# A change to a kernel

A Trainium2 kernel in raw Bass. Each change is traced through the code before it is run; then its result is given, and at the end why.

## The inputs

From the reference program:

~~~python
D_MODEL = 1024
BATCH = 1
SEQ = 1024
DEPTH = 1
GRID_W = 64
EPS = 1e-6
D_MIX = D_MODEL
NA_HEAD_DIM = 64
NA_WIDTH = D_MIX // 2
NA_HEADS = NA_WIDTH // NA_HEAD_DIM
NA_KH = 8
NA_KW = 16
DN_HEAD_DIM = 128
DN_WIDTH = D_MIX - NA_WIDTH
DN_HEADS = DN_WIDTH // DN_HEAD_DIM
DN_CONV = 5
DN_CHUNK = 64
IN_SIZES = (NA_WIDTH,) * 4 + (DN_WIDTH,) * 4 + (DN_HEADS,) * 4
D_IN = sum(IN_SIZES)
MIX_WIDTH = D_MODEL
FNET_WIDTH = MIX_WIDTH // 2
FNET_GROUPS = 4
FNET_GROUP_DIM = FNET_WIDTH // FNET_GROUPS
HEAD_DIM = 64
N_Q_HEADS = (MIX_WIDTH - FNET_WIDTH) // HEAD_DIM
N_KV_HEADS = 2
GQA_GROUP = N_Q_HEADS // N_KV_HEADS
ATTN_WIDTH = N_Q_HEADS * HEAD_DIM
KV_WIDTH = N_KV_HEADS * HEAD_DIM
IN_WIDTH = FNET_WIDTH + ATTN_WIDTH + 2 * KV_WIDTH
D_FF = 2752
AXIS_DIM = HEAD_DIM // 2
ROPE_THETA = 10000.0
Q_BLOCK = 128
_drawn_inputs = setup_inputs
def setup_inputs(seed=0):
    out = dict(first_inputs(seed))
    for name, value in second_inputs(seed + 1).items():
        if name != "x":
            out[name + "_2"] = value
    return out
def setup_inputs(seed=0):
    import zlib
    import numpy as np
    out = dict(_drawn_inputs(seed))
    spreads = {}
    factors = {'norm_w': 4.018,
     'qk_gain_q': 8.0,
     'qk_gain_k': 8.0,
     'rpb': 24.357,
     'dn_norm_w': 6.159,
     'ffn1_norm_2': 2.84,
     'mix_norm_2': 2.731,
     'fnet_b_2': 40.096,
     'q_norm_2': 8.0,
     'k_norm_2': 8.0,
     'ffn2_norm_2': 10.456}
    for name, (base, spread) in spreads.items():
        noise = np.random.default_rng([zlib.crc32(name.encode()), seed]).standard_normal(out[name].shape)
        drawn = base * np.exp(spread * noise) if base else spread * noise
        out[name] = __import__('jax').numpy.asarray(drawn.astype(out[name].dtype))
    for name, factor in factors.items():
        out[name] = (out[name] * factor).astype(out[name].dtype)
    return out
~~~

## The kernel

This version passes the check below. Parts that the changes do not touch are left out, as marked.

~~~python
import itertools
import numpy as np
from contextlib import ExitStack
L = 1024
D = 1024
KC = D // 128
FF = 2752
FT = 22
GROUPS = [4, 4, 4, 4, 3, 3]
EPS = 1e-6
N_INPROJ = 33
NEG = -1.0e30
# ... lines 13 to 25 left out
class Sig:
    def __init__(self, sem, step=1):
        self.sem, self.step, self.n, self.value, self.counting = sem, step, [0], {}, True
    def up(self, key):
        self.n[0] += self.step
        if self.counting:
            assert key not in self.value, key
            self.value[key] = self.n[0]
        return self.sem, self.step
    def note(self, key):
        self.value[key] = self.n[0]
# ... lines 37 to 42 left out
class Hand:
    def __init__(self, e):
        self.e, self.seen = e, {}
    def wait_ge(self, sig, key):
        if self.e is None:
            return
        v = sig.value[key]
        if v > self.seen.get(id(sig.n), 0):
            self.e.wait_ge(sig.sem, v)
            self.seen[id(sig.n)] = v
# ... lines 53 to 58 left out
class Ring:
    def __init__(self, bufs):
        self.bufs, self.at = bufs, {}
        self.again()
    def again(self):
        self.i, self.until = 0, [[] for _ in self.bufs]
    def take(self, key, until):
        i = self.i
        self.i = (i + 1) % len(self.bufs)
        before, self.until[i], self.at[key] = self.until[i], until, i
        return self.bufs[i], before
    def __getitem__(self, key):
        return self.bufs[self.at[key]]
def build(nc, A):
    import concourse.bass as bass
    from concourse import mybir
    F = mybir.dt.float32
# ... lines 76 to 78 left out
    AX = mybir.AxisListType.X
    MUL, ADD, SUB, MAX = ALU.mult, ALU.add, ALU.subtract, ALU.max
    cols, ncst = const_columns()
    top = ExitStack()
# ... lines 83 to 87 left out
    def kinds(name, n):
        s = sig(name)
        more = [s.kind() for _ in range(n - 1)]
        sigs.extend(more)
        return [s] + more
    def dma(name, n=None):
        if n is None:
            return sig("d_" + name, 16)
        return [sig(f"d_{name}{i}", 16) for i in range(n)]
# ... lines 97 to 101 left out
    def sb(stack, shape, dt=F):
        made[0] += 1
        return stack.enter_context(nc.sbuf_tensor(f"t{made[0]}", shape, dt))
# ... lines 105 to 111 left out
    ps = top.enter_context(nc.psum_tensor("ps", [128, 8, 512], F))
    slot = lambda s: ps[:, 2 * s:2 * s + 2, :].rearrange("p a n -> p (a n)")
    cst = sb(top, [128, ncst])
    C = lambda n, i=0, w=1: cst[:, cols[n][0] + i:cols[n][0] + i + w]
    nh = sb(top, [128, 46])
    NH = lambda n, i=0: nh[:, cols[n][0] + i:cols[n][0] + i + 1]
    IDENT = C("ident", 0, 128)
# ... lines 119 to 121 left out
    X = sb(top, [128, KC, L])
    NR, NS, AHEAD = 4, 3, 2
    NW = A["wts"].shape[0]
# ... lines 125 to 130 left out
    beta, G, eg, ed, neg, egl = (sb(gates, [128, 8, 8]) for _ in range(6))
    gt = sb(gates, [128, 8, 64])
    pre = ExitStack()
    na_tab = sb(pre, [128, 23 * 64])
    I_ = Tiles()
    with ExitStack() as st:
        I_.raw, I_.sp = weight_buffers(st)
        I_.H, I_.Lo = sb(st, [128, KC, L], R), sb(st, [128, KC, L], R)
# ... lines 139 to 155 stand in the diff
    D_ = Tiles()
    with ExitStack() as st:
        D_.dm = sb(st, [128, 4, 128])
        D_.R, D_.X, D_.Y, D_.D = ([[sb(st, [128, L]) for _ in range(2)] for _ in range(4)] for _ in range(4))
        D_.k, D_.vt = ([sb(st, [128, L]) for _ in range(4)] for _ in range(2))
        D_.var = [sb(st, [128, 24]) for _ in range(4)]
    gates.close()
    B_ = Tiles()
    bb = ExitStack()
    B_.raw, B_.sp = weight_buffers(bb)
    B_.acc, B_.sq, B_.rs = (sb(bb, [128, L]) for _ in range(3))
    pair = ExitStack()
    B_.H, B_.Lo = sb(pair, [128, KC, L], R), sb(pair, [128, KC, L], R)
# ... lines 169 to 183 left out
    B_.gq = sb(bb, [128, 4, L])
    Q_ = Tiles()
    with ExitStack() as st:
        Q_.cs = sb(st, [128, 2, L])
        Q_.rp = sb(st, [128, 128])
        Q_.big = [B_.acc, B_.sq, B_.rs]
        Q_.raw = sb(st, [128, L])
        Q_.KV = [sb(st, [128, L], R) for _ in range(2)]
        Q_.V = tuple(sb(st, [128, 8, 2, 128], R) for _ in range(2))
        Q_.Q = [tuple(sb(st, [128, L], R) for _ in range(2)) for _ in range(2)]
# ... lines 194 to 200 stand in the diff
        with ExitStack() as s2:
            B2.tmp = [sb(s2, [128, L]) for _ in range(4)]
        F2 = Tiles()
        with ExitStack() as s2:
# ... lines 205 to 208 left out
    def mm3(e, out, a, b, start, stop):
        (ah, al), (bh, bl) = a, b
        e.matmul(out, ah, bh, start=start, stop=False)
        e.matmul(out, ah, bl, start=False, stop=False)
        return e.matmul(out, al, bh, start=False, stop=stop)
    halves = [slice(0, 512), slice(512, 1024)]
    tok = [slice(128 * t, 128 * t + 128) for t in range(8)]
    table = [None]
    def act(e, out, in_, fn, scale=1.0, bias=None):
        if fn in (ACT.Exp, ACT.Ln) and table[0] != "lnexp":
            table[0] = "lnexp"
            e.preload_act_table_set("natural_log_exp_and_others")
        elif fn == ACT.Silu:
            table[0] = "silu"
        if bias is None:
            return e.activation(out, in_, fn, scale=scale)
        return e.activation(out, in_, fn, scale=scale, bias=bias)
    def ts(e, out, a, s1, s2, op0, op1=None):
        if op1 is None:
            return e.tensor_scalar(out, a, s1, None, op0)
        return e.tensor_scalar(out, a, s1, s2, op0, op1)
# ... lines 230 to 236 left out
        for s, key in also:
# ... lines 238 to 247 left out
    def sp_weights(e, w, n):
        if n >= NR and n - NR >= (0 if n < N_INPROJ else N_INPROJ):
            w.wait_ge(w_lo, n - NR)
        e.dma_start(bufs_of(n).raw[n % NR][:], A["wts"][n]).then_inc(*w_load[n % NR].up(n))
    def act_weights(e, w, n):
# ... lines 253 to 255 left out
        T = bufs_of(n)
        act(e, T.sp[n % NS][0][:], T.raw[n % NR][:], ACT.Copy).then_inc(*w_hi.up(n))
    def pool_weights(e, w, n):
        w.wait_ge(w_hi, n)
        T = bufs_of(n)
        hi, lo = T.sp[n % NS]
        e.tensor_tensor(lo[:], T.raw[n % NR][:], hi[:].bitcast(F), SUB).then_inc(*w_lo.up(n))
    def weights_of(n):
        hi, lo = bufs_of(n).sp[n % NS]
        return hi, lo
    def pe_half(e, w, n, out, half, H, Lo, ready, order=tuple(range(KC))):
        hi, lo = weights_of(n)
        w.wait_ge(w_lo, n)
        for i, k in enumerate(order):
            for s, key in ready(k):
                w.wait_ge(s, key)
            a = tok[k]
            m = mm3(e, out[:, halves[half]], (hi[:, a], lo[:, a]), (H[:, k, halves[half]], Lo[:, k, halves[half]]),
                    i == 0, i == KC - 1)
        return m
# ... lines 276 to 282 stand in the diff
                   else "dq" if row < 20 else "dk" if row < 24 else "dv" if row < 28 else "silu")
    kind_of = lambda n: kind.get(n, "")
    normed = lambda n: kind_of(n) in ("norm", "dq", "dk")
    conved = lambda n: kind_of(n) in ("dq", "dk", "dv")
# ... lines 287 to 294 left out
    def pe_inproj(e, w):
# ... lines 296 to 300 left out
        def turn(n, src, size):
            buf, before = aside.take(("turn", n), [(p_tk, n)] if n else [(p_gd, "gt")])
# ... lines 303 to 310 left out
        for n in steps_in:
            if n < N_INPROJ:
                if n >= 3:
                    w.wait_ge(p_y, n - 3)
                ready = lambda k: [(p_hi, k), (p_lo, k)]
                m = pe_half(e, w, n, slot(n % 3), 0, I_.H, I_.Lo, ready)
            if n == 0:
                buf, before = aside.take("x", [(p_var, "x")])
                factor(buf, before)
            if normed(n - 2):
                buf, before = aside.take(("sum", n - 2), [(p_var, n - 2)])
# ... lines 322 to 334 left out
            if n == 3:
                buf, before = aside.take("cum", [(p_gd, "ed")])
# ... lines 337 to 344 left out
            if n == 4:
                buf, before = aside.take("rows", [(p_gd, "rows")])
# ... lines 347 to 359 left out
    def dve_inproj(e, w):
# ... lines 361 to 417 left out
        for n in steps_in:
# ... lines 419 to 427 left out
            if 0 <= m < N_INPROJ:
# ... lines 429 to 441 left out
                if conved(m):
# ... lines 443 to 445 left out
                    before = [b for b in range(m) if conved(b)]
# ... lines 447 to 464 left out
                e.tensor_copy(I_.rows[:], slot(3)[0:64, 0:128]).then_inc(*p_gd.up("rows"))
    def act_inproj(e, w):
# ... lines 467 to 497 left out
        last = last_tk = None
        for n in steps_in:
# ... lines 500 to 512 left out
            if normed(m):
# ... lines 514 to 519 left out
                last = m
            m = n - 2
            if normed(m):
                row = IN_ORDER[m]
                scale, eps = {"norm": (1.0, "eps64") if row < 4 else (1.0 / 64, "eps"), "dq": (128.0, "eps128"),
                              "dk": (1.0, "eps")}[kind_of(m)]
                before = [b for b in range(m) if normed(b)]
# ... lines 527 to 550 left out
    def sp_inproj(e, w):
# ... lines 552 to 557 left out
        for n in steps_in:
# ... lines 559 to 578 left out
            if n == 4:
                w.wait_ge(p_gd, "rows")
                for t in range(8):
                    e.dma_start(grow_d[:, 128 * t:128 * t + 128], I_.rows[8 * t:8 * t + 8, :]).then_inc(
                        *row_store[1].up(t))
            if n == 20:
                w.wait_ge(p_lo, KC - 1)
                w.wait_ge(p_sq, KC - 1)
                for i in range(4):
                    sp_na_input(e, w, 0, i)
                e.dma_start(N_.tab[0][:], A["rpb"][0]).then_inc(*tab_load[0].up(0))
    tile_of = {row: n for n, row in enumerate(IN_ORDER)}
    def sp_na_input(e, w, c, i):
# ... lines 592 to 660 stand in the diff
        kk = (u.k0 - u.base) // 128 + c0 // 128
        n = (min(u.nk, c0 + 512) - c0) // 128
        if n:
# ... lines 664 to 775 stand in the diff
                                                   (na_one, u.c % 2)]
    def na_places(c, x):
        q, k, v, z = N_.raws[c % 2]
        qh, ql, kh, kl = N_.QK[c % 2]
# ... lines 780 to 783 left out
        two = lambda V: V[:].rearrange("p t j (h n) -> p t (j h) n", h=2)[:, :, 0:4:3, :]
        return v.rearrange("p (t j n) -> p t j n", t=8, j=2), two(N_.V[c % 2][0]), two(N_.V[c % 2][1])
    def pe_na(e, w):
        pe_attention(e, w, NA, na_operands, lambda i: None)
    def act_na(e, w):
        def prep(i):
            for c, x in na_prep.get(i, []):
# ... lines 791 to 797 stand in the diff
            for v, z in zip(values_of_head_pair(VH), values_of_head_pair(VL)):
                act(e, v, N_.one[:], ACT.Copy)
                m = act(e, z, N_.zero[:], ACT.Copy)
            m.then_inc(*na_one.up(i))
# ... lines 802 to 840 stand in the diff
    h_load = {n: dma("h" + n, 4) for n in ("k", "vt")}
    q_load, kt_load, z_load, dq_load = dma("dq"), dma("dkt", 3), dma("dz", 2), dma("dq2", 4)
    grow_load, brow_load = dma("grow", 2), dma("brow", 2)
    mask_load, gath, rb_load, wb_store, scat = dma("dm"), dma("gath"), dma("rb"), dma("wb"), dma("scat")
# ... lines 845 to 875 left out
    def pe_delta(e, w):
        def place(r, key, until):
            p, before = r.take(key, until)
# ... lines 879 to 1006 left out
                e.tensor_tensor(D_.R[h][d][:], slots_d["kk", h], D_.R[h][d][:], MUL).then_inc(*d_mt.up((h, d)))
# ... lines 1008 to 1112 left out
        for _ in blocks(0):
# ... lines 1114 to 1122 left out
        for _ in inverse:
# ... lines 1124 to 1309 left out
    W_DFT, W_TAB, W_FNET, W_OUT2, W_FFN2 = W_IN2 + 10, W_IN2 + 11, W_IN2 + 19, W_IN2 + 20, W_IN2 + 28
    def pe_slot(w, key, until):
        p, before = slots.take(key, until)
# ... lines 1313 to 1321 left out
    def pe_tile(e, w, n, T, ready, until, factor=None, order=tuple(range(KC))):
# ... lines 1323 to 1344 left out
        for s, key in ready:
# ... lines 1346 to 1364 left out
        for s, key in ready:
# ... lines 1366 to 1376 left out
        def __init__(self, name, first, T, order, src, stage):
            self.name, self.first, self.T, self.order, self.src, self.stage = name, first, T, order, src, stage
# ... lines 1379 to 1383 left out
        ready = lambda k: [(lo_by(k), (P.name, k))]
# ... lines 1385 to 1433 left out
        def __init__(self, name, first, T, F, stage, after):
            self.name, self.T, self.F, self.stage, self.after = name, T, F, stage, after
            self.plan, self.n_of, self.group_of, self.end_of = [], [], [], []
            self.n, self.i = first, 0
            self.gate_ups(GROUPS[0])
            for g in range(len(GROUPS)):
                if g + 1 < len(GROUPS):
                    self.gate_ups(1)
                self.plan.append(("down", g, self.n))
                self.n += 4
                self.end_of.append(self.n - 1)
                if g + 1 < len(GROUPS):
                    self.gate_ups(GROUPS[g + 1] - 1)
            self.last_up = self.n_of[-1] + 1
            self.group_of = [g for g, k in enumerate(GROUPS) for _ in range(k)]
            self.first_of = [sum(GROUPS[:g]) for g in range(len(GROUPS))]
# ... lines 1450 to 1563 left out
    def pe_mix2(e, w):
        for m in range(10):
            pe_tile(e, w, W_IN2 + m, B_, ready_of("mixn"), [(b_ev, W_IN2 + m)], factor="mixn" if m == 0 else None)
        hi, lo = weights_of(W_DFT)
# ... lines 1568 to 1584 left out
        for t in range(8):
            hi, lo = weights_of(W_TAB + t)
# ... lines 1587 to 1593 left out
        hi, lo = weights_of(W_FNET)
# ... lines 1595 to 1632 left out
    def dve_mix2(e, w):
        for m in range(10):
# ... lines 1635 to 1640 left out
            if m < 4:
                w.wait_ge(m_hi, m)
                e.tensor_tensor(M_.UL[:, m, :], M_.tmp[m % 3][:], M_.UH[:, m, :].bitcast(F),
                                SUB).then_inc(*m_lo.up(m))
        phase_end(e, w, "dve", "mix2a", q2_store, who=("act", "dve", "pool"), also=[(w_used, W_DFT - 1)])
        for t in range(8):
            w.wait_ge(t_hi, t)
            e.tensor_tensor(flat_t(TL, t), slots["t", t], flat_t(TH, t).bitcast(F), SUB).then_inc(*t_lo.up(t))
        for g in range(4):
# ... lines 1650 to 1653 left out
            e.tensor_tensor(y[:, 0:512], M_.cs[g % 2][:], p[:, 512:1024], SUB).then_inc(*g_sub.up(g))
            e.tensor_tensor(y[:, 1023:512:-1], M_.cs[g % 2][:, 1:512], p[:, 513:1024], ADD).then_inc(*g_add.up(g))
            w.wait_ge(t_y5, 0)
            e.tensor_copy(y[:, 512:513], M_.y5[:, 2 * g:2 * g + 1]).then_inc(*g_mid.up(g))
        for g in range(4):
# ... lines 1659 to 1661 left out
            ts(e, y[:], slots["m", g], C("fb", g), None, ADD).then_inc(*g_out.up(g))
    def pool_mix2(e, w):
# ... lines 1664 to 1668 left out
        for g in range(4):
            w.wait_ge(g_hi, g)
            e.tensor_tensor(M_.UL[:, g, :], M_.yb[g % 2][:], M_.UH[:, g, :].bitcast(F), SUB).then_inc(*g_lo.up(g))
    def sp_mix2(e, w):
        for m in range(10):
            sp_next(e, w, W_IN2 + m)
            if m >= 4:
                w.wait_ge(b_ev, W_IN2 + m)
# ... lines 1677 to 1689 stand in the diff
    q_var, q_f0, q_f1, q_n, q_sin, q_add, v_fill, v_lo = kinds("q_dve", 8)
    q_cos, q_lo = kinds("q_pool", 2)
    class Normed:
        def __init__(self, c):
            self.c = c
            self.sq, self.var, self.n = Q_.big0 if c == "k" else Q_.big
            self.raw, self.load = {"k": (Q_.first[0], (first_load[0], 0)), 0: (Q_.first[2], (first_load[2], 2))}.get(
                c, (Q_.raw, (raw_load, c)))
            self.hi, self.lo = Q_.KV if c == "k" else Q_.Q[c % 2]
            self.gain, self.eps, self.scale = ("kn", "eps", 1.0 / 64) if c == "k" else ("qn", "eps64", 1.0)
            self.prev = None if c == "k" else c - 1 if c else None
# ... lines 1701 to 1703 left out
    def gq_place(w, key, until):
        p, before = GQ.sring.take(key, until)
# ... lines 1706 to 1723 left out
    def act_norm(e, w, N, step):
        c = N.c
        if step == 0:
# ... lines 1727 to 1731 left out
            act(e, N.sq[:], N.raw[:], ACT.Square).then_inc(*q_sq.up(c))
        elif step == 2:
            w.wait_ge(q_var, c)
            act(e, N.n[:], N.var[:], ACT.Ln, scale=N.scale, bias=C(N.eps)).then_inc(*q_ln.up(c))
        elif step == 3:
            w.wait_ge(q_ln, c)
            act(e, N.sq[:], N.n[:], ACT.Exp, scale=-0.5).then_inc(*q_rs.up(c))
        elif step == 4:
            w.wait_ge(q_rs, c)
            act(e, N.n[:], N.sq[:], ACT.Square, scale=float(np.sqrt(N.scale))).then_inc(*q_rs2.up(c))
# ... lines 1742 to 1748 stand in the diff
        if step == 1:
            if N.prev is not None:
                w.wait_ge(q_lo, N.prev)
            elif c == 0:
                w.wait_ge(v_one, 0)
            w.wait_ge(q_sum, c)
            e.tensor_copy(N.var[:], GQ.sring["sum", c]).then_inc(*q_var.up(c))
        elif step == 5:
            w.wait_ge(q_rs2, c)
            w.wait_ge(q_var, c)
            e.scalar_tensor_tensor(N.n[:], N.var[:], EPS * 64, N.n[:], ADD, MUL).then_inc(*q_f0.up(c))
        elif step == 6:
            w.wait_ge(q_f0, c)
            e.scalar_tensor_tensor(N.sq[:], N.n[:], -3.0, N.sq[:], ADD, MUL).then_inc(*q_f1.up(c))
        elif step == 7:
            w.wait_ge(q_f1, c)
            e.scalar_tensor_tensor(N.n[:], N.raw[:], NH(N.gain), N.sq[:], MUL, MUL).then_inc(*q_n.up(c))
        elif step == 8:
            w.wait_ge(q_rot, c)
            w.wait_ge(rope_load[0], 0)
            e.tensor_tensor(N.sq[:], GQ.sring["rot", c], sin, MUL).then_inc(*q_sin.up(c))
        elif step == 9:
            w.wait_ge(q_sin, c)
            w.wait_ge(q_cos, c)
            e.tensor_tensor(N.n[:], N.var[:], N.sq[:], ADD).then_inc(*q_add.up(c))
    def pool_norm(e, w, N, step):
# ... lines 1775 to 1779 left out
        elif step == 10:
            w.wait_ge(q_hi, c)
            e.tensor_tensor(N.lo[:], N.n[:], N.hi[:].bitcast(F), SUB).then_inc(*q_lo.up(c))
    def first_norms(e, w, norm, values):
        two = [Normed("k"), Normed(0)]
        for s in range(11):
            for N in two:
                norm(e, w, N, s)
            if s == 0:
                values()
    def norms_between(e, w, norm):
# ... lines 1791 to 1798 stand in the diff
    def pe_gqa(e, w):
        def values():
            p = gq_place(w, "v", [(v_lo, 0)])
            w.wait_ge(first_load[1], 1)
            for t in tok:
                m = e.transpose(p[:, t], Q_.first[1][:, t], IDENT)
            m.then_inc(*v_turn.up(0))
# ... lines 1806 to 1808 left out
    def act_gqa(e, w):
        def values():
            w.wait_ge(v_turn, 0)
            p = GQ.sring["v"].rearrange("p (t f) -> p t f", t=8)
            for j in range(2):
                m = act(e, Q_.V[0][:, :, j, v_cols[j]], p[:, :, v_cols[j]], ACT.Copy)
            m.then_inc(*v_hi.up(0))
# ... lines 1816 to 1824 left out
    def dve_gqa(e, w):
        def values():
            w.wait_ge(v_hi, 0)
            p = GQ.sring["v"].rearrange("p (t f) -> p t f", t=8)
            for j in range(2):
                m = e.tensor_tensor(Q_.V[1][:, :, j, v_cols[j]], p[:, :, v_cols[j]],
                                    Q_.V[0][:, :, j, v_cols[j]].bitcast(F), SUB)
            m.then_inc(*v_lo.up(0))
        e.memset(Q_.big[0][:, 0:512], 1.0)
# ... lines 1834 to 1845 stand in the diff
            e.dma_start(Q_.first[n][:], pj[n]).then_inc(*first_load[n].up(n))
        e.dma_start(Q_.cs[:], A["rope"]).then_inc(*rope_load[0].up(0))
        e.dma_start(Q_.rp[:], A["rperm"]).then_inc(*rope_load[1].up(0))
        for c in range(1, 4):
            if c > 1:
                w.wait_ge(q_n, c - 1)
            e.dma_start(Q_.raw[:], pj[2 + c]).then_inc(*raw_load.up(c))
# ... lines 1853 to 1866 left out
    def sp_final(e, w):
        for k in range(KC):
            w.wait_ge(f_out, k)
            e.dma_start(A["out"][k], B2.fo[k % 4][:]).then_inc(*fo_store[k % 4].up(k))
# ... lines 1871 to 1951 left out
    def sp_all(e, w):
        e.dma_start(cst[:], A["cst"]).then_inc(*consts.up(0))
# ... lines 1954 to 1961 left out
        for i, k in enumerate(OUT1.order):
            w.wait_ge(lo_by(k), (OUT1.name, k))
            e.dma_start(X[:, k, :], A["xT"][k]).then_inc(*reload_in[k].up("again"))
# ... lines 1965 to 1968 left out
        phase_end(e, w, None, "ffn1", **ffn_end(FFN1))
        sp_mix2(e, w)
        phase_end(e, w, None, "mix2", yb_store)
        sp_gqa(e, w)
# ... lines 1973 to 1979 stand in the diff
    with top:
        block = top.enter_context(nc.Block())
        for e, program in ((Idle(), pe_all), (Idle(), act_all), (Idle(), dve_all), (Idle(), pool_all), (Idle(), sp_all)):
            table[0] = None
# ... lines 1984 to 2007 left out
def _layout(inputs):
    f = np.float32
    I = {k: np.asarray(v) for k, v in inputs.items()}
# ... lines 2011 to 2015 left out
    for name, src in (("norm1", I["norm_w"][0]), ("ffn1", I["ffn1_norm_2"]), ("mixn", I["mix_norm_2"]),
                      ("ffn2", I["ffn2_norm_2"]), ("fin", I["final_norm_2"])):
        put(name, src.reshape(8, 128).T)
    two = lambda a: np.concatenate([a, a])[:, None]
# ... lines 2020 to 2057 left out
        for g_, nk in enumerate(GROUPS):
# ... lines 2059 to 2081 left out
    tab = np.concatenate([np.cos(ang) * sc, np.sin(ang) * sc], 1).astype(f).reshape(8, 128, 1024)
# ... lines 2083 to 2089 left out
    rpb = I["rpb"][0]
    c, kc = np.arange(64), np.arange(64)
    lo = np.clip(c - 8, 0, 48)
# ... lines 2093 to 2111 left out
    tok = np.arange(L)
# ... lines 2113 to 2124 left out
    return dict(xT=np.ascontiguousarray(I["x"][0].T).reshape(8, 128, L), cst=cst, wts=wts,
                rpb=tabs.reshape(8, 128, 23 * 64), dmask=dm, rope=rope, rperm=rp, alt=alt)
def kernel(**inputs):
# ... lines 2128 to 2131 left out
    arrays, A = {}, {}
    for name, a in _layout(inputs).items():
        a = np.ascontiguousarray(a)
        arrays[f"in_{name}_dram"] = a
        A[name] = nc.dram_tensor(f"in_{name}_dram", a.shape, _mybir.dt.from_np(a.dtype), kind="ExternalInput").ap()
# ... lines 2137 to 2140 left out
~~~

## The check

Each version is built for the chip and then run in the instruction-level simulator with its race detector on. The run must end, and the outputs must be finite and agree with the reference within bounds. A version can fail by a data race, a semaphore race, a deadlock, NaN or inf, wrong values, a read of memory that it has not written, or a refusal by the build. The simulator fills memory that was never written with NaN and refuses most reads of bytes that still belong to an earlier tile.

## Change 1, to the kernel above

~~~diff
--- before.py
+++ after.py
@@ -139,17 +139,17 @@
         I_.ev = [sb(st, [128, L + 4]) for _ in range(4)]
         I_.cv, I_.t1, I_.t2, I_.t3, I_.rf, I_.tk, I_.rs = (sb(st, [128, L]) for _ in range(7))
         I_.nA, I_.rows = sb(st, [64, 1]), sb(st, [64, 128])
-    def attention_buffers(st, T, pair_keys):
-        T.P = [sb(st, [128, L]) for _ in range(2)]
+    def attention_buffers(st, T, pair_keys, more=()):
+        T.P = [[sb(st, [128, L]) for _ in range(2)], list(more) + [sb(st, [128, L]) for _ in range(3 - len(more))]]
         T.PT = [(sb(st, [128, pair_keys, 256], R), sb(st, [128, pair_keys, 256], R)) for _ in range(2)]
         T.nmx = [sb(st, [128, 2]) for _ in range(4)]
-        T.rec, T.rec2 = sb(st, [128, L]), sb(st, [128, L])
+        T.rec, T.rec2 = sb(st, [128, 512]), sb(st, [128, 512])
     N_ = Tiles()
     with ExitStack() as st:
         N_.raws = [tuple(X[:, 4 + i, :] for i in range(4)), tuple(sb(st, [128, L])[:] for _ in range(4))]
         N_.QK = [tuple(sb(st, [128, L], R) for _ in range(4)) for _ in range(2)]
         N_.V = [tuple(sb(st, [128, 8, 2, 128], R) for _ in range(2)) for _ in range(2)]
-        N_.tab = [na_tab, sb(st, [128, 23 * 64])]
+        N_.tab = [na_tab] + [sb(st, [128, 23 * 64]) for _ in range(3)]
         N_.one, N_.zero = sb(st, [128, 8, 64]), sb(st, [128, 8, 64])
         attention_buffers(st, N_, 6)
     pre.close()
@@ -194,7 +194,7 @@
         with ExitStack() as s3:
             Q_.big0 = [sb(s3, [128, L]) for _ in range(3)]
             Q_.first = [sb(s3, [128, L]) for _ in range(3)]
-        attention_buffers(st, Q_, 8)
+        attention_buffers(st, Q_, 8, (B_.raw[1], B_.raw[2]))
     B2 = Tiles()
     with ExitStack() as st:
         B2.H, B2.Lo = sb(st, [128, KC, L], R), sb(st, [128, KC, L], R)
@@ -276,7 +276,7 @@
     x_in = dma("x", KC)
     store_ev, store_tk, row_store = dma("ev", 4), dma("tk"), dma("row", 2)
     na_park, na_back = dma("park", 4), dma("back", 4)
-    na_load, tab_load = [dma(f"na{i}_", 4) for i in range(2)], dma("tab", 2)
+    na_load, tab_load = [dma(f"na{i}_", 4) for i in range(2)], dma("tab", 4)
     kind = {}
     for n, row in enumerate(IN_ORDER):
         kind[n] = ("gates" if row == 32 else "norm" if row < 8 else "v" if row < 12 else "silu" if row < 16
@@ -592,69 +592,85 @@
         n = tile_of[4 * i + c]
         w.wait_ge(*((store_tk, n) if i == 2 else (store_ev[n % 4], n)))
         e.dma_start(N_.raws[c % 2][i], pj[4 * i + c]).then_inc(*na_load[c % 2][i].up(c))
-    class Unit:
-        def __init__(self, i, c, j, t, nk, k0, base, b0=0):
-            self.i, self.c, self.j, self.t, self.nk, self.k0, self.base, self.b0 = i, c, j, t, nk, k0, base, b0
-            self.h = 2 * c + j
-            self.rows = slice(64 * j, 64 * j + 64)
+    class Pair:
+        def __init__(self, i, c, t, nk, k0, base, b0=0):
+            self.i, self.c, self.t, self.nk, self.k0, self.base, self.b0 = i, c, t, nk, k0, base, b0
             self.banks = range(0, nk, 512)
+            self.last = (i, self.banks[-1])
     class Attention:
-        def __init__(self, T, units, bias, name):
-            self.T, self.units, self.bias = T, units, bias
+        def __init__(self, T, pairs, bias, name):
+            self.T, self.pairs, self.bias = T, pairs, bias
             self.score, self.turn, self.value = (sig(name + n) for n in ("score", "turn", "value"))
             self.top, self.neg, self.lo, self.rec_a, self.rec_b, self.out = kinds(name + "dve", 6)
             self.exp, self.hi, self.ln, self.rec = kinds(name + "act", 4)
             self.sring = ring([slot(0), slot(1)])
             self.tring = ring([ps[:, 4, :], ps[:, 5, :]])
+        def P(self, i, j):
+            return self.T.P[j][i % len(self.T.P[j])]
+    rows_of = lambda j: slice(64 * j, 64 * j + 64)
+    lag = lambda j: 1 + j
     def value_steps(u):
         if u.nk % 128 == 0:
             return [(i, 128, 0, 256) for i in range(u.nk // 128)]
         return [(1, 128, 0, 256), (2, 128, 0, 256), (3, 128, 0, 256), (0, 128, 0, 128), (4, 64, 0, 128),
                 (4, 128, 128, 256), (5, 64, 128, 256)]
     def pe_attention(e, w, S, operands, aside):
-        T, units = S.T, S.units
-        n = len(units)
-        for i in range(n + 2):
+        T, pairs = S.T, S.pairs
+        n = len(pairs)
+        def scores(u):
+            (qh, ql), (kh, kl), _, ready = operands(u)
+            places = [S.sring.take((u.i, j), [(S.top if S.bias else S.exp, (u.i, j))]) for j in range(2)]
+            for _, before in places:
+                for s, key in before:
+                    w.wait_ge(s, key)
+            for s, key in ready:
+                w.wait_ge(s, key)
+            a = tok[u.t]
+            for c in u.banks:
+                b = slice(c, min(u.nk, c + 512))
+                k = slice(u.k0 + b.start, u.k0 + b.stop)
+                for x, (q, kk) in enumerate(((qh, kh), (qh, kl), (ql, kh))):
+                    for j in range(2):
+                        r = rows_of(j)
+                        m = e.matmul(places[j][0][:, b], q[r, a], kk[r, k], start=x == 0, stop=x == 2)
+                        if x == 2 and c == u.banks[-1]:
+                            m.then_inc(*S.score.up((u.i, j)))
+        def transposes(u, j):
+            w.wait_ge(S.exp, (u.i, j))
+            for c0 in u.banks:
+                p, before = S.tring.take((u.i, c0, j), [(S.lo, (u.i, c0, j))])
+                for s, key in before:
+                    w.wait_ge(s, key)
+                for c in range(c0, min(u.nk, c0 + 512), 128):
+                    k = min(128, u.nk - c)
+                    m = e.transpose(p[0:k, c - c0:c - c0 + 128], S.P(u.i, j)[:, c:c + k], IDENT)
+                m.then_inc(*S.turn.up((u.i, c0, j)))
+        def values(two, j):
+            u = pairs[2 * two + 1]
+            _, _, (VH, VL), ready = operands(u)
+            o = ps[:, 6 + j, :]
+            if two >= 2 and two % 2 == 0:
+                w.wait_ge(S.out, (two // 2 - 1, j))
+            for s, key in ready:
+                w.wait_ge(s, key)
+            w.wait_ge(S.lo, u.last + (j,))
+            ph, pl = T.PT[j]
+            q0 = 256 * (two % 2)
+            steps = value_steps(u)
+            for x, (kt, k, a, b) in enumerate(steps):
+                v = u.base // 128 + kt
+                m = mm3(e, o[:, q0 + a:q0 + b], (VH[0:k, v, j, :], VL[0:k, v, j, :]),
+                        (ph[0:k, kt, a:b], pl[0:k, kt, a:b]), x == 0, x == len(steps) - 1)
+            m.then_inc(*S.value.up((two, j)))
+        for i in range(n + 4):
             if i < n:
-                u = units[i]
-                (qh, ql), (kh, kl), _, ready = operands(u)
-                p, before = S.sring.take(i, [(S.top, i)] if S.bias else [(S.exp, i)])
-                for s, key in before + ready:
-                    w.wait_ge(s, key)
-                for c in u.banks:
-                    b = slice(c, min(u.nk, c + 512))
-                    a, k = tok[u.t], slice(u.k0 + b.start, u.k0 + b.stop)
-                    m = mm3(e, p[:, b], (qh[u.rows, a], ql[u.rows, a]), (kh[u.rows, k], kl[u.rows, k]), True, True)
-                m.then_inc(*S.score.up(i))
-            if 1 <= i <= n:
-                u = units[i - 1]
-                w.wait_ge(S.exp, i - 1)
-                for c0 in u.banks:
-                    p, before = S.tring.take((i - 1, c0), [(S.lo, (i - 1, c0))])
-                    for s, key in before:
-                        w.wait_ge(s, key)
-                    for c in range(c0, min(u.nk, c0 + 512), 128):
-                        k = min(128, u.nk - c)
-                        m = e.transpose(p[0:k, c - c0:c - c0 + 128], T.P[(i - 1) % 2][:, c:c + k], IDENT)
-                    m.then_inc(*S.turn.up((i - 1, c0)))
-            if i >= 2 and i % 2:
-                u = units[i - 2]
-                g, two = (i - 2) // 4, (i - 2) // 2
-                _, _, (VH, VL), ready = operands(u)
-                o = ps[:, 6 + g % 2, :]
-                if u.t % 4 == 1 and g >= 2:
-                    w.wait_ge(S.out, g - 2)
-                for s, key in ready:
-                    w.wait_ge(s, key)
-                w.wait_ge(S.lo, (i - 2, u.banks[-1]))
-                ph, pl = T.PT[two % 2]
-                q0 = (u.t % 4 - 1) * 128
-                steps = value_steps(u)
-                for x, (kt, k, a, b) in enumerate(steps):
-                    v = u.base // 128 + kt
-                    m = mm3(e, o[:, q0 + a:q0 + b], (VH[0:k, v, u.j, :], VL[0:k, v, u.j, :]),
-                            (ph[0:k, kt, a:b], pl[0:k, kt, a:b]), x == 0, x == len(steps) - 1)
-                m.then_inc(*S.value.up(two))
+                scores(pairs[i])
+            for j in range(2):
+                two = (i - 3 - j) // 2
+                if i >= 3 + j and (i - 3 - j) % 2 == 0 and two < n // 2:
+                    values(two, j)
+                if 0 <= i - lag(j) < n:
+                    transposes(pairs[i - lag(j)], j)
             aside(i)
     def turned(u, c0, p, ph, pl):
         o = 128 * (u.t % 2)
@@ -664,112 +680,122 @@
             return (p[:, 0:n * 128].rearrange("p (k n) -> p k n", k=n), ph[:, kk:kk + n, o:o + 128],
                     pl[:, kk:kk + n, o:o + 128])
         return p[0:64, 0:128], ph[0:64, kk, o:o + 128], pl[0:64, kk, o:o + 128]
+    def ending_of(S, i, j, after):
+        two = (i - after - 3 - j) // 2
+        if i - after >= 3 + j and (i - after - 3 - j) % 2 == 0 and two % 2 and two < len(S.pairs) // 2:
+            return two // 2
     def act_attention(e, w, S, aside):
-        T, units = S.T, S.units
-        n = len(units)
-        for i in range(n + 7):
-            if i >= 6 and (i - 6) % 4 == 0 and (i - 6) // 4 < n // 4:
-                g = (i - 6) // 4
-                u = units[4 * g]
-                a, c = u.rows, slice(512 * (u.t // 4), 512 * (u.t // 4) + 512)
-                w.wait_ge(S.ln, g)
-                act(e, T.rec[a, c], T.rec[a, c], ACT.Exp, scale=-1.0).then_inc(*S.rec.up(g))
-            if 1 <= i <= n:
-                u = units[i - 1]
-                two = (i - 1) // 2
-                if two >= 2:
-                    w.wait_ge(S.value, two - 2)
-                for c0 in u.banks:
-                    w.wait_ge(S.turn, (i - 1, c0))
-                    src, hi, lo = turned(u, c0, S.tring[i - 1, c0], *T.PT[two % 2])
-                    act(e, hi, src, ACT.Copy).then_inc(*S.hi.up((i - 1, c0)))
+        T, pairs = S.T, S.pairs
+        n = len(pairs)
+        def large(u, j):
+            two = u.i // 2
+            if two >= 1:
+                w.wait_ge(S.value, (two - 1, j))
+            for c0 in u.banks:
+                w.wait_ge(S.turn, (u.i, c0, j))
+                src, hi, lo = turned(u, c0, S.tring[u.i, c0, j], *T.PT[j])
+                act(e, hi, src, ACT.Copy).then_inc(*S.hi.up((u.i, c0, j)))
+        def exps(u, j):
+            b = S.P(u.i, j)[:, 0:u.nk]
+            k = u.i - len(T.P[j])
+            if k >= 0:
+                w.wait_ge(S.turn, pairs[k].last + (j,))
+            w.wait_ge(S.neg, (u.i, j))
+            src = b if S.bias else S.sring[u.i, j][:, 0:u.nk]
+            act(e, b, src, ACT.Exp, bias=T.nmx[(2 * u.i + j) % 4][:, 0:1]).then_inc(*S.exp.up((u.i, j)))
+        for i in range(n + 8):
+            for j in range(2):
+                g = ending_of(S, i, j, 1)
+                if g is not None:
+                    a = rows_of(j)
+                    w.wait_ge(S.ln, (g, j))
+                    act(e, T.rec[a, :], T.rec[a, :], ACT.Exp, scale=-1.0).then_inc(*S.rec.up((g, j)))
+            if 0 <= i - 1 < n:
+                large(pairs[i - 1], 0)
             if i < n:
-                u = units[i]
-                b, nmx = T.P[i % 2][:, 0:u.nk], T.nmx[i % 4]
-                if i >= 2:
-                    u2 = units[i - 2]
-                    w.wait_ge(S.turn, (i - 2, u2.banks[-1]))
-                w.wait_ge(S.neg, i)
-                src = b if S.bias else S.sring[i][:, 0:u.nk]
-                act(e, b, src, ACT.Exp, bias=nmx[:, 0:1]).then_inc(*S.exp.up(i))
-            if i >= 5 and (i - 5) % 4 == 0 and (i - 5) // 4 < n // 4:
-                g = (i - 5) // 4
-                u = units[4 * g + 3]
-                a, b, c = u.rows, slice(64 - 64 * u.j, 128 - 64 * u.j), slice(512 * (u.t // 4), 512 * (u.t // 4) + 512)
-                w.wait_ge(S.value, 2 * g + 1)
-                if g >= 4:
-                    w.wait_ge(S.out, g - 4)
-                act(e, T.rec[a, c], ps[b, 6 + g % 2, :], ACT.Ln).then_inc(*S.ln.up(g))
+                exps(pairs[i], 0)
+            if 0 <= i - 2 < n:
+                large(pairs[i - 2], 1)
+            if i < n:
+                exps(pairs[i], 1)
+            for j in range(2):
+                g = ending_of(S, i, j, 0)
+                if g is not None:
+                    w.wait_ge(S.value, (2 * g + 1, j))
+                    if g:
+                        w.wait_ge(S.out, (g - 1, j))
+                    act(e, T.rec[rows_of(j), :], ps[rows_of(1 - j), 6 + j, :], ACT.Ln).then_inc(*S.ln.up((g, j)))
             aside(i)
     def dve_attention(e, w, S, out, before, aside):
-        T, units = S.T, S.units
-        n = len(units)
-        group = lambda i, d: (i - d) // 4 if i >= d and (i - d) % 4 == 0 and (i - d) // 4 < n // 4 else None
-        def places(g):
-            u = units[4 * g]
-            return (u, u.rows, slice(64 - 64 * u.j, 128 - 64 * u.j), slice(512 * (u.t // 4), 512 * (u.t // 4) + 512),
-                    ps[:, 6 + g % 2, :])
-        for i in range(n + 7):
-            if i < n:
-                u = units[i]
-                p, b, nmx = S.sring[i][:, 0:u.nk], T.P[i % 2][:, 0:u.nk], T.nmx[i % 4]
-                w.wait_ge(S.score, i)
-                if i >= 4:
-                    w.wait_ge(S.exp, i - 4)
-                if S.bias:
-                    if i >= 2:
-                        w.wait_ge(S.turn, (i - 2, units[i - 2].banks[-1]))
-                    for s, key in before(u):
-                        w.wait_ge(s, key)
-                    e.tensor_tensor_reduce(b, p, T.tab[u.h % 2][:, u.b0:u.b0 + u.nk], 1.0, NEG, ADD, MAX,
-                                           nmx[:, 1:2]).then_inc(*S.top.up(i))
-                    w.wait_ge(S.top, i)
-                    ts(e, nmx[:, 0:1], nmx[:, 1:2], -1.0, None, MUL).then_inc(*S.neg.up(i))
-                else:
-                    e.tensor_reduce(nmx[:, 0:1], p, AX, MAX, negate=True).then_inc(*S.neg.up(i))
-            g = group(i, 7)
-            if g is not None:
-                u, a, b, c, o = places(g)
-                w.wait_ge(S.rec_a, g)
-                e.scalar_tensor_tensor(T.rec[a, c], T.rec2[a, c], -2.0, T.rec[a, c], ADD,
-                                       MUL).then_inc(*S.rec_b.up(g))
-            if 1 <= i <= n:
-                u = units[i - 1]
-                for c0 in u.banks:
-                    src, hi, lo = turned(u, c0, S.tring[i - 1, c0], *T.PT[(i - 1) // 2 % 2])
-                    w.wait_ge(S.hi, (i - 1, c0))
-                    e.tensor_tensor(lo, src, hi.bitcast(F), SUB).then_inc(*S.lo.up((i - 1, c0)))
-            g = group(i, 6)
-            if g is not None:
-                u, a, b, c, o = places(g)
-                w.wait_ge(S.rec, g)
-                e.tensor_tensor(T.rec2[a, c], o[b, :], T.rec[a, c], MUL).then_inc(*S.rec_a.up(g))
-            g = group(i, 7)
-            if g is not None:
-                u, a, b, c, o = places(g)
-                w.wait_ge(S.rec_b, g)
-                e.scalar_tensor_tensor(out(u)[a, c], o[a, :], -1.0, T.rec[a, c], MUL, MUL).then_inc(*S.out.up(g))
+        T, pairs = S.T, S.pairs
+        n = len(pairs)
+        def tops(u, j):
+            p, nmx = S.sring[u.i, j][:, 0:u.nk], T.nmx[(2 * u.i + j) % 4]
+            w.wait_ge(S.score, (u.i, j))
+            if u.i >= 2:
+                w.wait_ge(S.exp, (u.i - 2, j))
+            if S.bias:
+                b = S.P(u.i, j)[:, 0:u.nk]
+                k = u.i - len(T.P[j])
+                if k >= 0:
+                    w.wait_ge(S.turn, pairs[k].last + (j,))
+                table_, ready = before(u, j)
+                for s, key in ready:
+                    w.wait_ge(s, key)
+                e.tensor_tensor_reduce(b, p, table_[:, u.b0:u.b0 + u.nk], 1.0, NEG, ADD, MAX,
+                                       nmx[:, 1:2]).then_inc(*S.top.up((u.i, j)))
+                w.wait_ge(S.top, (u.i, j))
+                ts(e, nmx[:, 0:1], nmx[:, 1:2], -1.0, None, MUL).then_inc(*S.neg.up((u.i, j)))
+            else:
+                e.tensor_reduce(nmx[:, 0:1], p, AX, MAX, negate=True).then_inc(*S.neg.up((u.i, j)))
+        def small_part(u, j):
+            for c0 in u.banks:
+                src, hi, lo = turned(u, c0, S.tring[u.i, c0, j], *T.PT[j])
+                w.wait_ge(S.hi, (u.i, c0, j))
+                e.tensor_tensor(lo, src, hi.bitcast(F), SUB).then_inc(*S.lo.up((u.i, c0, j)))
+        for i in range(n + 8):
+            for j in range(2):
+                if i < n:
+                    tops(pairs[i], j)
+                g = ending_of(S, i, j, 2)
+                if g is not None:
+                    a, o = rows_of(j), ps[:, 6 + j, :]
+                    w.wait_ge(S.rec_a, (g, j))
+                    e.scalar_tensor_tensor(T.rec[a, :], T.rec2[a, :], -2.0, T.rec[a, :], ADD,
+                                           MUL).then_inc(*S.rec_b.up((g, j)))
+                if 0 <= i - lag(j) < n:
+                    small_part(pairs[i - lag(j)], j)
+                if g is not None:
+                    c = slice(512 * (g % 2), 512 * (g % 2) + 512)
+                    w.wait_ge(S.rec_b, (g, j))
+                    e.scalar_tensor_tensor(out(g // 2)[a, c], o[a, :], -1.0, T.rec[a, :], MUL,
+                                           MUL).then_inc(*S.out.up((g, j)))
+                g = ending_of(S, i, j, 1)
+                if g is not None:
+                    a = rows_of(j)
+                    w.wait_ge(S.rec, (g, j))
+                    e.tensor_tensor(T.rec2[a, :], ps[rows_of(1 - j), 6 + j, :], T.rec[a, :],
+                                    MUL).then_inc(*S.rec_a.up((g, j)))
             aside(i)
     def values_of_head_pair(V):
         return [V[:, :, j, 64 * (1 - j):64 * (1 - j) + 64] for j in range(2)]
-    na_units = []
+    na_pairs = []
     for c_ in range(4):
-        for j_ in range(2):
-            for t_ in range(8):
-                if t_ < 2:
-                    nk_, k0_, b0_ = 512, 0, (7 - 2 * t_ - 1) * 64
-                elif t_ >= 6:
-                    nk_, k0_, b0_ = 512, 512, (8 - 2 * t_ + 7 - 1) * 64
-                else:
-                    nk_, k0_, b0_ = 576, (2 * t_ - 4) * 64, 14 * 64
-                na_units.append(Unit(len(na_units), c_, j_, t_, nk_, k0_, [0, 0, 256, 512][t_ // 2], b0_))
-    NA = Attention(N_, na_units, True, "na_")
+        for t_ in range(8):
+            if t_ < 2:
+                nk_, k0_, b0_ = 512, 0, (7 - 2 * t_ - 1) * 64
+            elif t_ >= 6:
+                nk_, k0_, b0_ = 512, 512, (8 - 2 * t_ + 7 - 1) * 64
+            else:
+                nk_, k0_, b0_ = 576, (2 * t_ - 4) * 64, 14 * 64
+            na_pairs.append(Pair(len(na_pairs), c_, t_, nk_, k0_, [0, 0, 256, 512][t_ // 2], b0_))
+    NA = Attention(N_, na_pairs, True, "na_")
     na_fill, na_one, na_hi, na_lo, na_gate = sig("na_fill"), sig("na_one"), sig("na_hi0"), sig("na_lo0"), sig("na_gate")
-    last_unit = lambda c: 16 * c + 15
+    last_pair = lambda c: 8 * c + 7
     na_prep = {-1: [(0, "q"), (0, "k"), (0, "v")]}
     for c_ in range(1, 4):
-        na_prep[16 * (c_ - 1) + 7] = [(c_, "q"), (c_, "k")]
-        na_prep[16 * (c_ - 1) + 8] = [(c_, "v")]
+        na_prep[8 * (c_ - 1) + 4] = [(c_, "q"), (c_, "k")]
+        na_prep[8 * (c_ - 1) + 5] = [(c_, "v")]
     def na_operands(u):
         qh, ql, kh, kl = N_.QK[u.c % 2]
         return (qh, ql), (kh, kl), N_.V[u.c % 2], [(na_lo, (u.c, "q")), (na_lo, (u.c, "k")), (na_lo, (u.c, "v")),
@@ -791,7 +817,7 @@
                 src, hi, lo = na_places(c, x)
                 w.wait_ge(na_load[c % 2]["qkv".index(x)], c)
                 if c >= 2:
-                    w.wait_ge(*((NA.value, last_unit(c - 2) // 2) if x == "v" else (NA.score, last_unit(c - 2))))
+                    w.wait_ge(*((NA.value, (4 * (c - 2) + 3, 1)) if x == "v" else (NA.score, (last_pair(c - 2), 1))))
                 act(e, hi, src, ACT.Copy).then_inc(*na_hi.up((c, x)))
         w.wait_ge(na_fill, 0)
         for i, (VH, VL) in enumerate(N_.V):
@@ -802,39 +828,42 @@
         prep(-1)
         act_attention(e, w, NA, prep)
     def pool_na(e, w):
-        for i in range(-1, len(na_units) + 7):
+        for i in range(-1, len(na_pairs) + 8):
             for c, x in na_prep.get(i, []):
                 src, hi, lo = na_places(c, x)
                 w.wait_ge(na_hi, (c, x))
                 e.tensor_tensor(lo, src, hi.bitcast(F), SUB).then_inc(*na_lo.up((c, x)))
-            if i >= 22 and (i - 22) % 16 == 0:
-                c = (i - 22) // 16
-                w.wait_ge(NA.out, 4 * c + 3)
+            if i >= 14 and (i - 14) % 8 == 0:
+                c = (i - 14) // 8
+                for j in range(2):
+                    w.wait_ge(NA.out, (2 * c + 1, j))
                 w.wait_ge(na_load[c % 2][3], c)
                 e.tensor_tensor(X[:, c, :], X[:, c, :], N_.raws[c % 2][3], MUL).then_inc(*na_gate.up(c))
     def dve_na(e, w):
         e.memset(N_.one[:], 1.0)
         e.memset(N_.zero[:], 0.0).then_inc(*na_fill.up(0))
-        dve_attention(e, w, NA, lambda u: X[:, u.c, :], lambda u: [(tab_load[u.h % 2], u.h)], lambda i: None)
+        dve_attention(e, w, NA, lambda c: X[:, c, :],
+                      lambda u, j: (N_.tab[(2 * u.c + j) % 4], [(tab_load[(2 * u.c + j) % 4], 2 * u.c + j)]),
+                      lambda i: None)
     def sp_na(e, w):
+        def table_in(h):
+            if h >= 4:
+                w.wait_ge(NA.top, (last_pair((h - 4) // 2), h % 2))
+            e.dma_start(N_.tab[h % 4][:], A["rpb"][h]).then_inc(*tab_load[h % 4].up(h))
         def park(c):
             w.wait_ge(na_gate, c)
             e.dma_start(na_d[c], X[:, c, :]).then_inc(*na_park[c].up(c))
+        table_in(1)
         for c in range(1, 4):
-            for h in (2 * c - 1, 2 * c):
-                if h >= 2:
-                    w.wait_ge(NA.top, 8 * (h - 2) + 7)
-                e.dma_start(N_.tab[h % 2][:], A["rpb"][h]).then_inc(*tab_load[h % 2].up(h))
-                if h == 2 * c - 1:
-                    for i in range(4):
-                        if c >= 2:
-                            w.wait_ge(na_gate, c - 2)
-                            w.wait_ge(na_lo, (c - 2, "v"))
-                        sp_na_input(e, w, c, i)
-                    if c >= 2:
-                        park(c - 2)
-        w.wait_ge(NA.top, 8 * 5 + 7)
-        e.dma_start(N_.tab[1][:], A["rpb"][7]).then_inc(*tab_load[1].up(7))
+            for i in range(3):
+                if c >= 2:
+                    w.wait_ge(na_lo, (c - 2, "qkv"[i]))
+                sp_na_input(e, w, c, i)
+            table_in(2 * c)
+            table_in(2 * c + 1)
+            if c >= 2:
+                park(c - 2)
+            sp_na_input(e, w, c, 3)
         park(2)
         park(3)
     HD = [(h, d) for h in range(4) for d in range(2)]
@@ -1677,13 +1706,13 @@
                 e.dma_start(pj[m - 4], M_.tmp[m % 3][:]).then_inc(*q2_store[m % 3].up(m))
         phase_end(e, w, None, "mix2a", q2_store, who=("act", "dve", "pool"), also=[(w_used, W_DFT - 1)])
         e.dma_start(M_.y5[:, 0:2], A["alt"]).then_inc(*alt_load.up(0))
-        for n in range(W_DFT, W_FNET + 1):
+        for n in range(W_DFT, W_FNET - 1):
             sp_next(e, w, n)
         for g in range(4):
             w.wait_ge(g_out, g)
             e.dma_start(mixd2[g], M_.yb[g % 2][:]).then_inc(*yb_store[g % 2].up(g))
-    gqa_units = [Unit(16 * c + 8 * j + t, c, j, t, 1024, 0, 0) for c in range(4) for j in range(2) for t in range(8)]
-    GQ = Attention(Q_, gqa_units, False, "gq_")
+    gqa_pairs = [Pair(8 * c + t, c, t, 1024, 0, 0) for c in range(4) for t in range(8)]
+    GQ = Attention(Q_, gqa_pairs, False, "gq_")
     first_load, rope_load, raw_load = dma("gf", 3), dma("rope", 2), dma("gr")
     q_sum, q_rot, v_turn = kinds("q_pe", 3)
     q_sq, q_ln, q_rs, q_rs2, q_hi, v_one, v_hi = kinds("q_act", 7)
@@ -1742,7 +1771,7 @@
         elif step == 10:
             w.wait_ge(q_add, c)
             if c != "k" and c >= 2:
-                w.wait_ge(GQ.score, last_unit(c - 2))
+                w.wait_ge(GQ.score, (last_pair(c - 2), 1))
             act(e, N.hi[:], N.n[:], ACT.Copy).then_inc(*q_hi.up(c))
     def dve_norm(e, w, N, step):
         c = N.c
@@ -1791,8 +1820,9 @@
         later = {c: Normed(c) for c in range(1, 4)}
         def between(i):
             for c in range(1, 4):
-                if 0 <= i - (16 * c - 13) <= 5:
-                    for s in (2 * (i - (16 * c - 13)), 2 * (i - (16 * c - 13)) + 1):
+                k = i - (8 * c - 7)
+                if 0 <= k <= 5:
+                    for s in (2 * k, 2 * k + 1):
                         norm(e, w, later[c], s)
         return between
     v_cols = [slice(64 * j, 64 * j + 64) for j in range(2)]
@@ -1834,12 +1864,12 @@
         e.memset(Q_.big[1][:, 0:512], 0.0).then_inc(*v_fill.up(0))
         first_norms(e, w, dve_norm, values)
         phase_end(e, w, "dve", "gqa0", **gqa_end)
-        dve_attention(e, w, GQ, lambda u: B_.gq[:, u.c, :], None, norms_between(e, w, dve_norm))
+        dve_attention(e, w, GQ, lambda c: B_.gq[:, c, :], None, norms_between(e, w, dve_norm))
     def pool_gqa(e, w):
         first_norms(e, w, pool_norm, lambda: None)
         phase_end(e, w, "pool", "gqa0", **gqa_end)
         between = norms_between(e, w, pool_norm)
-        for i in range(len(gqa_units)):
+        for i in range(len(gqa_pairs)):
             between(i)
     def sp_gqa(e, w):
         for n in range(3):
@@ -1973,7 +2003,7 @@
         phase_end(e, w, None, "gqa")
         for k in range(4):
             e.dma_start(B2.tmp[k][:], mixd2[k]).then_inc(*mix_in[k].up("in"))
-        for n in range(W_OUT2, NW):
+        for n in range(W_FNET - 1, NW):
             sp_next(e, w, n)
         phase_end(e, w, None, "ffn2", **ffn_end(FFN2))
         sp_final(e, w)
~~~

### Trace

1. Hunks in order.
 - Attention buffers: `T.P` becomes two rings, two tiles for j=0 and three for j=1. `rec`/`rec2` shrink to 512 columns. `N_.tab` grows to four tables.
 - `Q_` passes `B_.raw[1]`, `B_.raw[2]` as P tiles. `tab_load` becomes four semaphores.
 - `Unit` becomes `Pair` (both heads at once). `pe_attention` is rewritten: scores in slots 0/1 (banks 0-3), transposes in banks 4/5, outputs in bank 6+j, and `T.PT[j]` per head.
 - `act_attention` and `dve_attention` are rewritten around `lag` and `ending_of`. NA pairs, prep points and the gate move.
 - `dve_na`/`sp_na` get new table indices and load order. `sp_mix2` stops at `W_FNET - 1` and `sp_all` resumes there.
 - GQ pairs, the norm wait and `between` are re-spaced.

2. Buffers. NA adds three P tiles (12 KiB) and two tables (2 x 5888 B), and saves 4 KiB in `rec`/`rec2`. The printed NA tiles give raws 16 KiB, QK 32, V 32, three tables 17.25, one/zero 4, P 20, PT 24 and rec 4, so 149.25 KiB apart from `nmx`. With X at 32, `na_tab` 5.75 and the gates 3.5 this is about 191 KiB, against about 208 usable by the Trainium skill's SBUF page. The constants' width is left out, but nothing printed exceeds the limit. GQ adds one new P tile (4 KiB) and loses 4 KiB.

3. Scores. `places[j]` takes two ring entries per pair. In NA, j=0 gets slot 0 and j=1 gets slot 1. The six matmuls per bank alternate row groups 0-63 and 64-127. Do two row tiles write one bank? No: j=0 writes banks 0-1 and j=1 writes banks 2-3. Each bank has its own `start=x == 0`, so the interleaving does not clear the other group's bits. For nk=576 the banks are c=0 and c=512, with 64 columns in the second. The signal is attached at x=2 in the last bank for each j. Reuse waits on `S.top (i-1, j)` before the writes.

4. P reuse. For j=0, pair i overwrites the tile of i-2, and `tops` waits `S.turn` of `pairs[i-2].last + (0,)`, the key that `transposes` raises with `(u.i, c0, j)`. For j=1 the distance is three and the ring holds three. Closed by `k = u.i - len(T.P[j])`.

5. PT reuse. Pair 2 (two=1), j=0: `large` waits `S.value (0, 0)`. PE raises it in trip 3 (i-3=0), before `transposes(pairs[2], 0)` in the same trip. For j=1, value (0,1) comes in trip 4, before `transposes(pairs[2], 1)`. The order is consistent.

6. First trips of PE.
 - Trip 0: scores(0).
 - Trip 1: scores(1), transposes(0, j=0).
 - Trip 2: scores(2), transposes(1,0), transposes(0,1).
 - Trip 3: scores(3), values(0,0), transposes(2,0), transposes(1,1).
 - Trip 4: scores(4), transposes(3,0), values(0,1), transposes(2,1).
 - Trip 5: scores(5), values(1,0), transposes(4,0), transposes(3,1).
 - Trip 6: scores(6), transposes(5,0), values(1,1), transposes(4,1).

 Values(1,0) needs `S.lo (3, last, 0)`. Pair 3 was transposed for j=0 in trip 4 and DVE does its small part in trip 4, so that wait can be met.

7. The output bank. In trip 7, j=0, `two = (7-3)//2 = 2`, so PE issues `values(2, 0)` before `transposes(pairs[6], 0)`. Inside it, `if two >= 2 and two % 2 == 0: w.wait_ge(S.out, (two // 2 - 1, j))` waits for out (0,0). Which DVE trip raises out (0,0), and what stands ahead of it?

8. `ending_of(S, i, 0, 2)` needs i-2 >= 3, (i-5) even and two=(i-5)//2 odd. The first such i is 7, with two=1 and g=0. DVE trip 7, j=0 is therefore: tops(7,0); wait `rec_a (0,0)`; `rec_b`; `small_part(pairs[6], 0)` because `lag(0)` is 1; and only then wait `rec_b` and raise `S.out.up((0, 0))`.

9. Does the small part depend on the waiting PE? `small_part(pairs[6], 0)` executes `w.wait_ge(S.hi, (6, c0, 0))`. ACT raises it in `large(pairs[6], 0)`, its trip 7, after `w.wait_ge(S.turn, (6, c0, 0))`. The turn of (6, c0, 0) comes from PE's `transposes(pairs[6], 0)` in trip 7, which follows `values(2, 0)` in PE program order. The cycle is: PE waits out (0,0); DVE must first pass hi (6,0,0); ACT must first pass turn (6,0,0); PE issues that only after its wait.

10. Could the wait on out be skipped by `Hand`? It is dropped only when `seen` already covers the value. `top, neg, lo, rec_a, rec_b, out` come from one `kinds` call. If they share the counter (`kind` itself is left out), the value of out (0,0) lies above lo (6,0,0), which PE cannot have seen. If they were separate, PE has no earlier wait on out at all. Either way the wait is emitted.

11. Could PE run its transpose first? The Trainium skill's tensor-engine page allows only LDWEIGHTS to be pulled ahead of matmuls; matmuls, and transposes as a form of them, stay in program order. DVE is strict FIFO, so out cannot pass the blocked small part. Pair 6 is t=6 of c=0, nk=512, one bank (c0=0), so no other trip supplies its turn or hi.

12. Is everything before trip 7 reachable? ln (0,0) is in ACT trip 6 (`ending_of(..., 6, 0, 0)` is None, since 6-3 is odd, so this needs correcting). With after=0 the condition is i-3 even and two=(i-3)//2 odd, so i=5: ln in trip 5 after value (1,0). Rec is in ACT trip 6 and rec_a in DVE trip 6, which gives rec_b in trip 7. All of these are met from PE trip 5, so the chain reaches the cycle of step 9.

13. The j=1 side has the same shape. PE trip 8 runs values(2,1), waiting out (0,1), before transposes(6,1). DVE trip 8 runs small_part(6,1) before out (0,1). It would close a second cycle.

14. Remaining places.
 - SP loads: `table_in(4)` waits top of pair 7, j=0, the last reader of table 0. Input q of c=2 waits `na_lo (0,"q")`, whose increment follows hi. z of c=2 waits behind `park(0)`, hence behind the gate.
 - The gate at i=14 waits out (1,0) and (1,1).
 - Weight prefetch: `sp_next` is left out. Whether it loads n+2 decides which loads are deferred past GQ, and that cannot be read here. It comes long after NA.
 - The GQ norm wait uses `last_pair`, consistent with eight pairs per c.

15. Weighing. No unordered access was found in the NA trips before 7, and the space sum shows no overrun. The cycle PE out (0,0), DVE hi (6,0,0), ACT turn (6,0,0), PE is fixed by program order and holds on every schedule, in the first attention phase. The kernel is expected to stop there with PE, ACT and DVE waiting on each other, before any output is stored.

Verdict before the run: it deadlocks (chance of passing: 3 in 100).

### Result

The version deadlocked.

~~~text
DeadlockException: Deadlock detected!
simulate(): machine quiescent with 45 timeline(s) still parked — deadlock:
  core 0 I-15062: parked on SemWait { wait: SyncWait { sync_type: semaphore, id: 154, ant_name: Some("na_value"), wait_mode: sem_ge_imm, wait_value: Some(5), wait_reg: None }, receive_overhead_ns: 4 }
  core 0 I-17893: parked on SemWait { wait: SyncWait { sync_type: semaphore, id: 156, ant_name: Some("na_act"), wait_mode: sem_ge_imm, wait_value: Some(37), wait_reg: None }, receive_overhead_ns: 7 }
  core 0 I-20899: parked on SemWait { wait: SyncWait { sync_type: semaphore, id: 159, ant_name: Some("na_hi0"), wait_mode: sem_ge_imm, wait_value: Some(7), wait_reg: None }, receive_overhead_ns: 35 }
  core 0 I-2127: parked on SemWait { wait: SyncWait { sync_type: semaphore, id: 155, ant_name: Some("na_dve"), wait_mode: sem_ge_imm, wait_value: Some(52), wait_reg: None }, receive_overhead_ns: 29 }
[cut]
~~~

## Trying a fix

Step 9 found it: PE is parked on `na_dve` 52, out (0,0); DVE on `na_act` 37, hi (6,0,0). ACT already stops at `na_value` 5, value (2,0), inside `large`. `na_hi0` 7 is Pool's later wait. Out must precede `small_part`; step 13's head is covered too.

~~~diff
--- before.py
+++ after.py
@@ -764,6 +764,4 @@
                     e.scalar_tensor_tensor(T.rec[a, :], T.rec2[a, :], -2.0, T.rec[a, :], ADD,
                                            MUL).then_inc(*S.rec_b.up((g, j)))
-                if 0 <= i - lag(j) < n:
-                    small_part(pairs[i - lag(j)], j)
                 if g is not None:
                     c = slice(512 * (g % 2), 512 * (g % 2) + 512)
@@ -771,4 +769,6 @@
                     e.scalar_tensor_tensor(out(g // 2)[a, c], o[a, :], -1.0, T.rec[a, :], MUL,
                                            MUL).then_inc(*S.out.up((g, j)))
+                if 0 <= i - lag(j) < n:
+                    small_part(pairs[i - lag(j)], j)
                 g = ending_of(S, i, j, 1)
                 if g is not None:
~~~

In trip 7 DVE now needs only score (7,0), rec_a and rec_b before out (0,0), all independent of the blocked `values(2, 0)`. Trip 8 closes likewise for head 1, and GQ shares the loop. Signal values follow the new program order, and no buffer grows. The main remaining risk is the deferred weight loads: left-out ACT or Pool code might want `W_OUT2` before GQ. A hidden race there would also fail the run. Chance of passing: 80 in 100.

The patched version passed the check.

The pass confirms the cause and that left-out weight code tolerates the deferred loads; the patched version was not run on a chip. It cures the cycle for both heads, keeps the change and adds no wait; the small part only moves from between `rec_b` and out to after out. "DVE now needs only score (7,0), rec_a and rec_b" is false: `tops(7, 0)` also waits exp (5, 0), its table, the turn of pair 5 and its own top.

## Why change 1 failed

The deciding rule is program order in the code: each engine's queue holds at its first unmet wait, so a chip would hang too (not run). Reordering PE alone would not help, since `large(pairs[6], 0)` waits value (2, 0) too. Before the change, outputs alternated over two banks (`6 + g % 2`, wait on `S.out, g - 2`): out 0 came in DVE trip 7 and was needed only in PE trip 11.

The trace in hindsight. The forecast was right and the cause real; steps 7 to 9 decided it. Step 9 names ACT's block as the turn of (6, c0, 0) and omits the earlier wait on value (2, 0), where the message parks ACT; both come from PE after its out wait, so the cycle stands.

Step 12 is false in "ln (0,0) is in ACT trip 6", which it corrects to 5, and in "All of these are met from PE trip 5": DVE reaches rec_a only after the small part of (5, 0), which needs PE trip 6.

Step 10 left the shared counter open; 37 and 52 fit shared counters. Step 13's second cycle was not reached; the patched version lacks it, as DVE trip 8 raises out (0, 1) before the small part of (6, 1). Step 14 leaves the prefetch to an unprinted `sp_next`.

To carry over. When a change to a software-pipelined loop makes a bank or buffer be reused sooner, as here with one output bank for each head, find the trip in which its release is raised and the trip in which the writer waits for it. Check that nothing ahead of the release, on any engine that the release depends on, needs work that the writer issues after that wait.
